# A change to a kernel

A Trainium2 kernel in raw Bass. Each change is traced through the code before it is run; then its result is given, and at the end why.

## The inputs

From the reference program:

~~~python
D_MODEL = 1024
BATCH = 1
SEQ = 1024
DEPTH = 1
DEC_BATCH = 8
DEC_SEQ = 4
PAST_LEN = 4096
PAGE_SIZE = 128
POOL_WINDOWS = (2, 4, 8, 16)
N_POOL_GROUPS = len(POOL_WINDOWS)
POOL_WIDTH = D_MODEL // 2
POOL_GROUP = POOL_WIDTH // N_POOL_GROUPS
POOL_HIST = max(POOL_WINDOWS) - 1
ATTN_GROUPS = ((128, 1), (512, 4), (2048, 16))
N_ATTN_GROUPS = len(ATTN_GROUPS)
HEAD_DIM = 64
HEADS_PER_GROUP = D_MODEL // 256
GROUP_WIDTH = HEADS_PER_GROUP * HEAD_DIM
ROPE_THETA = 10000.0
QB = 128
D_FF = 11 * D_MODEL // 4
CONV_W = 3
RMS_EPS = 1e-6
GATE_OFF = POOL_WIDTH + 3 * N_ATTN_GROUPS * GROUP_WIDTH
IN_WIDTH = GATE_OFF + 2 * D_MODEL
kernel_name = 'hybrid_pool_dilated_attn_convffn_step'
_drawn_inputs = setup_inputs
def setup_inputs(seed: int = 0) -> dict:
    key = jax.random.key(seed)
    ks = iter(jax.random.split(key, 32))
    def nrm(shape, scale):
        return scale * jax.random.normal(next(ks), shape, jnp.float32)
    wb = [min(w, PAST_LEN) for w, _ in ATTN_GROUPS]
    kvs = (DEPTH, DEC_BATCH)
    hd = (HEADS_PER_GROUP, HEAD_DIM)
    return {
        'x_prompt': nrm((BATCH, SEQ, D_MODEL), 1.0),
        'x_sample': nrm((DEC_BATCH, DEC_SEQ, D_MODEL), 1.0),
        'state_pool': nrm((DEPTH, DEC_BATCH, POOL_HIST, POOL_WIDTH), 1.0),
        'cache_k_w128': nrm(kvs + (wb[0],) + hd, 1.0),
        'cache_v_w128': nrm(kvs + (wb[0],) + hd, 1.0),
        'cache_k_w512': nrm(kvs + (wb[1],) + hd, 1.0),
        'cache_v_w512': nrm(kvs + (wb[1],) + hd, 1.0),
        'cache_k_w2048': nrm(kvs + (wb[2],) + hd, 1.0),
        'cache_v_w2048': nrm(kvs + (wb[2],) + hd, 1.0),
        'state_ffn_conv': nrm((DEPTH, DEC_BATCH, CONV_W - 1, 2 * D_FF), 1.0),
        'norm_mix_pre': 1.0 + nrm((DEPTH, D_MODEL), 0.05),
        'norm_mix_post': 1.0 + nrm((DEPTH, D_MODEL), 0.05),
        'norm_ffn_pre': 1.0 + nrm((DEPTH, D_MODEL), 0.05),
        'norm_ffn_post': 1.0 + nrm((DEPTH, D_MODEL), 0.05),
        'w_in': nrm((DEPTH, D_MODEL, IN_WIDTH), D_MODEL ** -0.5),
        'b_gate': nrm((DEPTH, 2 * D_MODEL), 0.1),
        'pool_w': nrm((DEPTH, N_POOL_GROUPS, POOL_GROUP, POOL_GROUP), POOL_GROUP ** -0.5),
        'pool_scale': 1.0 + nrm((DEPTH, POOL_WIDTH), 0.1),
        'w_branch_pool': nrm((DEPTH, POOL_WIDTH, D_MODEL), POOL_WIDTH ** -0.5),
        'w_branch_attn': nrm((DEPTH, GROUP_WIDTH, D_MODEL), GROUP_WIDTH ** -0.5),
        'w_out': nrm((DEPTH, D_MODEL, D_MODEL), D_MODEL ** -0.5),
        'ffn_w_up': nrm((DEPTH, D_MODEL, 2 * D_FF), D_MODEL ** -0.5),
        'ffn_conv_w': nrm((DEPTH, CONV_W, 2 * D_FF), CONV_W ** -0.5),
        'ffn_conv_b': nrm((DEPTH, 2 * D_FF), 0.02),
        'ffn_w_down': nrm((DEPTH, D_FF, D_MODEL), D_FF ** -0.5),
    }
def setup_inputs(seed=0):
    import zlib
    import numpy as np
    out = dict(_drawn_inputs(seed))
    spreads = {}
    factors = {'ffn_conv_b': 3.542}
    for name, (base, spread) in spreads.items():
        noise = np.random.default_rng([zlib.crc32(name.encode()), seed]).standard_normal(out[name].shape)
        drawn = base * np.exp(spread * noise) if base else spread * noise
        out[name] = __import__('jax').numpy.asarray(drawn.astype(out[name].dtype))
    for name, factor in factors.items():
        out[name] = (out[name] * factor).astype(out[name].dtype)
    return out
~~~

## The kernel

This version passes the check below. Parts that the changes do not touch are left out, as marked.

~~~python
from contextlib import ExitStack
import numpy as np
import concourse.bass as bass
from concourse import mybir
F32 = mybir.dt.float32
F32R = mybir.dt.float32r
ALU = mybir.AluOpType
ACT = mybir.ActivationFunctionType
AX_X = mybir.AxisListType.X
P = 128
D = 1024
KC = D // P
TP = 1024
NB, NT = 8, 4
TS = NB * NT
T = TP + TS
PAST = 4096
NH, DH = 4, 64
GW = NH * DH
# ... lines 20 to 22 left out
QKV = 3 * GW
POOLS = (2, 4, 8, 16)
PW = 512
# ... lines 26 to 28 left out
FC = F // P
SCALE = DH ** -0.5
EPS = 1e-6
NTILE = 9
LAST = T - P
OWN = P - TS
# ... lines 35 to 61 left out
def build(nc, io):
    ctx = ExitStack()
    with ctx:
# ... lines 65 to 67 left out
        def at(offset):
            place = [base + offset]
            def sb(name, shape, dt=F32):
                t = nc.alloc_sbuf_tensor_at(name, shape, dt, offset=place[0])
                place[0] += -(-4 * int(np.prod(shape[1:])) // 64) * 64
                assert place[0] <= nc.sbuf_usable_end, name
                return t
            sb.end = lambda: place[0] - base
            return sb
        sb = at(0)
# ... lines 78 to 83 left out
        eps = sb("eps", [P, 1])
# ... lines 85 to 87 left out
        ss = sb("ss", [P, 2, NTILE])
        rms = sb("rms", [P, 2, NTILE])
        rstd = sb("rstd", [P, 2, NTILE])
# ... lines 91 to 105 left out
        hT_hi = sb("hT_hi", [P, KC, T], F32R)
        hT_lo = sb("hT_lo", [P, KC, T], F32R)
        V = sb.end()
        sb = at(V)
        xnat = sb("xnat", [P, NTILE, D])
        X_END = sb.end()
        hn = [sb(f"hn{s}", [P, D]) for s in range(2)]
        gb = sb("gb", [P, D])
        junk = sb("junk", [P, D])
# ... lines 115 to 117 left out
        sb = at(V)
# ... lines 119 to 126 left out
        sb = at(N_END)
# ... lines 128 to 130 left out
        sb = at(V)
# ... lines 132 to 145 left out
        sb = at(SAMPLES)
# ... lines 147 to 149 left out
        Y = X_END
        sb = at(Y)
        poolT_hi = sb("poolT_hi", [P, 4, T], F32R)
        poolT_lo = sb("poolT_lo", [P, 4, T], F32R)
# ... lines 154 to 156 left out
        sb = at(Y)
        sga = sb("sga", [P, KC, T])
        assert SAMPLES >= Z
        EW = 16 + TP + NB * 20
        sb = at(V)
# ... lines 162 to 172 left out
        assert sb.end() <= Y
        sb = at(V)
# ... lines 175 to 178 left out
        an = sb("an", [P, NTILE - 1, GW])
# ... lines 180 to 184 left out
        assert sb.end() <= Y
        sb = at(V)
        attnT_hi = sb("attnT_hi", [P, 2, T], F32R)
        attnT_lo = sb("attnT_lo", [P, 2, T], F32R)
        wo_stage = [sb(f"wo_stage{k}", [P, D]) for k in range(4)]
        assert sb.end() <= Y
        sb = at(Y)
        mg_hi = [sb(f"mg_hi{s}", [P, KC, P], F32R) for s in range(2)]
        mg_lo = [sb(f"mg_lo{s}", [P, KC, P], F32R) for s in range(2)]
# ... lines 194 to 207 stand in the diff
        cacc = [[sb(f"cacc{s}{j}", [P, T]) for j in range(3)] for s in range(2)]
        cgel = sb("cgel", [P, T])
        cact = [sb(f"cact{s}", [P, T]) for s in range(2)]
        chist = sb("chist", [P, 2, P])
        ctail = [sb(f"ctail{s}", [P, 2 + 2 * NB]) for s in range(2)]
        cnat = sb("cnat", [2 + 2 * NB, 2, P])
        sb = at(HT)
        wd_stage = [sb(f"wd_stage{s}", [P, D]) for s in range(2)]
        wd_hi = [sb(f"wd_hi{s}", [P, D], F32R) for s in range(2)]
        wd_lo = [sb(f"wd_lo{s}", [P, D], F32R) for s in range(2)]
# ... lines 218 to 220 left out
        gfin = sb("gfin", [P, D])
        fjunk = sb("fjunk", [P, D])
        ytmp = [sb(f"ytmp{s}", [P, D]) for s in range(2)]
        assert sb.end() <= V
        PS = ctx.enter_context(nc.psum_tensor("PS", [P, 8, 512], F32))
        zs = nc.dram_tensor("zs", (NG, T, QKV), F32, kind="Internal").ap()
        os_ = nc.dram_tensor("os", (NG, TP, OW), F32, kind="Internal").ap()
# ... lines 228 to 241 left out
        def rows_of(dram, g, i, u):
# ... lines 243 to 245 left out
            if g == 1:
                v = dram[1, 0:TP].rearrange("(n p r) c -> n r p c", p=P, r=4)
# ... lines 248 to 257 left out
        eps_set = sem("eps_set")
        par_turned = sem("par_turned")
        par_done = sem("par_done")
        x_in = [sem(f"x_in{n}") for n in range(3)]
        gain_in = sem("gain_in")
        ss_done = sem("ss_done")
        rms_done = [sem(f"rms_done{n}") for n in range(2)]
        rstd_done = [sem(f"rstd_done{n}") for n in range(2)]
        hn_ready = [sem(f"hn_ready{n}") for n in range(2)]
        ht_turned = [sem(f"ht_turned{n}") for n in range(2)]
        ht_hi = [sem(f"ht_hi{n}") for n in range(2)]
        ht_done = [sem(f"ht_done{n}") for n in range(2)]
# ... lines 270 to 308 left out
        p_out_lo = sem("p_out_lo")
        pw_split = sem("pw_split")
        p_nat = sem("p_nat")
        sig_done = sem("sig_done")
        merge_done = sem("merge_done")
# ... lines 314 to 345 left out
        o_x2 = sem("o_x2")
# ... lines 347 to 371 left out
        PAIR_GP, PAIR_GA, PAIR_BA, PAIR_UP = 2, 10, 14, 15
# ... lines 373 to 377 left out
        def _(sp):
            def load_x(sems, waits=None):
                sp.dma_start(xnat[:, 0:4, :], xp[0:512].rearrange("(n p) d -> p n d", p=P)).then_inc(sems[0], 16)
                sp.dma_start(xnat[:, 4:8, :], xp[512:1024].rearrange("(n p) d -> p n d", p=P)).then_inc(sems[1], 16)
                sp.dma_start(xnat[0:OWN, 8, :], xp[LAST:TP]).then_inc(sems[2], 16)
                sp.dma_start(xnat[OWN:P, 8, :], xs).then_inc(sems[2], 16)
            load_x(x_in)
            sp.dma_start(gb[:, :], io["norm_mix_pre"][0].partition_broadcast(P)).then_inc(gain_in, 16)
# ... lines 386 to 396 left out
            def load_qw_group(g):
                c0 = g * QKV + PW
# ... lines 399 to 414 left out
            with sp.Fori(0, 2) as i:
                for m, (u, g) in enumerate(UNITS):
                    sp.wait_ge(a_pv, i * NU + (m + (4 if g == 2 else 1)))
                    for part, rows in rows_of(zs, g, i, u):
                        sp.dma_start(qkv[g][u % SLOTS[g]][part, :], rows).then_inc(qkv_in[g][u % SLOTS[g]], 16)
# ... lines 420 to 446 left out
            def load_gated(c):
                q = c * 2 + 2 * (PAIR_GP - GATE // P)
# ... lines 449 to 457 left out
            sp.wait_ge(p_out_lo, 4)
            sp.wait_ge(p_nat, 1)
            load_rows(0)
            with sp.Fori(GATE // P + 1, GATE // P + KC) as c:
                load_gated(c)
                load_rows(c - GATE // P)
            with sp.Fori((GATE + D) // (2 * P), (GATE + 2 * D) // (2 * P)) as c:
                q = c * 2 + 2 * (PAIR_GA - (GATE + D) // (2 * P))
# ... lines 466 to 477 left out
                if k >= 4:
                    sp.wait_ge(wo_lo_done, k - 3)
                sp.dma_start(wo_stage[k % 4][:, :], w_out[:, k, :]).then_inc(qw_in[k % 4], 16)
            sp.wait_ge(wo_lo_done, KC)
# ... lines 482 to 488 stand in the diff
                q = f * 2 + 2 * PAIR_UP
                load_tw(q, 0, w_up[:, :, bass.ds(f * P, P)], KC)
                load_tw(q + 1, 1, w_up[:, :, bass.ds(f * P + F, P)], KC)
            def load_history(f):
# ... lines 493 to 499 left out
            with sp.Fori(0, NB) as b:
# ... lines 501 to 506 left out
            with sp.Fori(2 * NB, FC - 1) as f:
# ... lines 508 to 511 left out
            sp.dma_start(gfin[:, :], io["norm_ffn_post"][0].partition_broadcast(P)).then_inc(gain_in, 16)
            for s in range(2):
                sp.wait_ge(act_out[s], 16 * FC // 2)
            for G in range(3):
                c0 = 3 * P * G
                wide = min(3 * P, T - c0)
                with sp.Fori(0, FC // 2) as i:
                    for s in range(2):
# ... lines 520 to 523 left out
                        sp.dma_start(as_stage[s][:, 0:wide], acts[bass.ds(f * P, P), c0:c0 + wide]).then_inc(wd_in[s], 16)
# ... lines 525 to 530 left out
        def _(pool):
            pool.memset(eps[:, :], EPS).then_inc(eps_set, 1)
            def store_qkv(g):
                for n in range(NTILE):
                    part = slice(OWN, P) if n == 8 else slice(0, P)
                    rows = slice(TP, T) if n == 8 else slice(n * P, n * P + P)
                    pool.wait_ge(rope_done, g * 9 + (n + 1 + 3))
                    pool.dma_start(zs[bass.ds(g, 1), rows, 0:2 * GW].rearrange("a p c -> (a p) c"),
                                   zr[n % 3][part, :]).then_inc(zr_out[n % 3], 16)
                for n in range(NTILE):
                    part = slice(OWN, P) if n == 8 else slice(0, P)
                    rows = slice(TP, T) if n == 8 else slice(n * P, n * P + P)
                    pool.wait_ge(vr_ready, g * 9 + (n + 1 + 3))
                    pool.dma_start(zs[bass.ds(g, 1), rows, 2 * GW:QKV].rearrange("a p c -> (a p) c"),
                                   vr[n % 3][part, :]).then_inc(vr_out[n % 3], 16)
# ... lines 546 to 552 left out
            with pool.Fori(0, 2) as i:
                for m in range(NU + 3):
                    if m < NU:
# ... lines 556 to 558 left out
                        pool.tensor_tensor(qb[s][:, :, :], k, qb[s][:, :, :], ALU.mult).then_inc(s_prod, 1)
                    if m >= 3:
                        u, g = UNITS[m - 3]
                        pool.wait_ge(a_out, i * NU + (m - 2 + 3))
                        for part, rows in rows_of(os_, g, i, u):
                            pool.dma_start(rows, ost[g][u % 2][part, :]).then_inc(ost_out[g][u % 2], 16)
            def state(dst, src):
                pool.dma_start(dst, src).then_inc(state_out, 16)
            for g, (w, _) in enumerate(WINDOWS):
                keep = min(w, TP)
                for a, name in ((1, "k"), (2, "v")):
                    state(outs[name, g, "p"][0], zs[g, TP - keep:TP, a * GW:(a + 1) * GW])
                    state(outs[name, g, "s"][:, w - NT:w, :],
                          zs[g, TP:T, a * GW:(a + 1) * GW].rearrange("(b t) c -> b t c", t=NT))
# ... lines 573 to 578 left out
            pool.wait_ge(ht_done[1], 9 + 2)
            pool.memset(chist[:, :, :], 0.0).then_inc(chist_clear, 1)
            with pool.Fori(0, FC // 2) as i:
# ... lines 582 to 591 left out
            for n in range(NTILE):
                pool.wait_ge(y_ready, n + 1)
                dst, part = (ys, slice(OWN, P)) if n == 8 else (yp[n * P:n * P + P], slice(0, P))
                pool.dma_start(dst, ytmp[n % 2][part, :]).then_inc(y_out[n % 2], 16)
        @block.tensor
        def _(pe):
            def credit(s, n):
                pe.nop().then_inc(s, n)
            for s in ht_turned:
# ... lines 601 to 604 left out
            credit(o_mm, 2)
            credit(wd_used, 2)
            def turn_tiles(u, tiles):
                def tile(n, s):
# ... lines 609 to 615 stand in the diff
                    for s in range(2):
                        tile(i * 2 + s, s)
                tile(8, 0)
            pe.wait_ge(const_in, 16 * 10)
            pe.transpose(PS[:, 6, 0:NPAR_A], par_a[:, :], ident[0:NPAR_A, 0:NPAR_A])
            pe.transpose(PS[:, 6, NPAR_A:NPAR_A + NPAR_B], par_b[:, :], ident[0:NPAR_B, 0:NPAR_B]).then_inc(par_turned, 1)
            turn_tiles(0, hn)
            def project(g, w_hi, w_lo, width, first, bank, free, done):
                for n in range(NTILE):
                    t0 = LAST if n == 8 else n * P
                    pe.wait_ge(free, g * 9 + (n + 1))
                    for k in range(KC):
                        if n == 0:
                            pe.wait_ge(qw_lo, g * 16 + (first + k + 1 + 4))
                        for j, (x, w) in enumerate(((hT_hi, w_hi), (hT_hi, w_lo), (hT_lo, w_hi))):
                            last = pe.matmul(PS[:, bank + n % 3, 0:width], x[:, k, t0:t0 + P], w[:, k, :],
                                             start=(k == 0 and j == 0), stop=(k == KC - 1 and j == 2))
                    last.then_inc(done, 1)
            pe.wait_ge(ht_done[0], 9 + 2)
            with pe.Fori(0, NG) as g:
# ... lines 636 to 690 left out
            def channels(pair, s, kc, x_hi, x_lo, free, copied):
                pe.wait_ge(tw_lo_done, pair * 2 + (s + 1 + 2))
                pe.wait_ge(free, copied)
                for k in range(kc):
                    for j, (w, x) in enumerate(((tw_hi, x_hi), (tw_hi, x_lo), (tw_lo, x_hi))):
                        for b in range(NBLK):
                            last = pe.matmul(PS[:, 3 * s + b, 0:BW], w[s][:, k, :], x[:, k, b * BW:(b + 1) * BW],
                                             start=(k == 0 and j == 0), stop=(k == kc - 1 and j == 2))
                last.then_inc(tp_done[s], 1)
# ... lines 700 to 711 left out
            channels(0, 0, KC, hT_hi, hT_lo, p_out_lo, 0)
# ... lines 713 to 717 left out
            channels(0, 1, KC, hT_hi, hT_lo, p_out_lo, 0)
# ... lines 719 to 721 left out
            last.then_inc(s_turned, 1)
            pe.wait_ge(pw_split, 2)
            map_pooled(0)
            channels(1, 0, KC, hT_hi, hT_lo, p_out_lo, 1)
# ... lines 726 to 739 stand in the diff
                        if g == 0:
                            rows = sPT[:, 0, :].rearrange("p (b t h) -> p b t h", t=NT, h=NH)[:, bass.ds(j, 1), :, h]
                            out = PS[0:DH, 6, 0:P].rearrange("p (b t h) -> p b t h", t=NT, h=NH)[:, bass.ds(j, 1), :, h]
                            last = pe.matmul(out.rearrange("p b t -> p (b t)"), vt[0][:, 0, h * DH:(h + 1) * DH],
                                             rows.rearrange("p b t -> p (b t)"), start=True, stop=True)
                            continue
                        for t in range(NT):
                            r = j * (NT * NH) + (t * NH + h)
# ... lines 748 to 754 stand in the diff
                for x in range(2):
                    for c in range(2):
                        last = pe.transpose(PS[:, 7, (2 * x + c) * P:(2 * x + c + 1) * P],
                                            an[:, 2 * i + x, c * P:(c + 1) * P], ident[:, :])
                last.then_inc(c_turned, 1)
            def attn_gates(i):
                channels(i + PAIR_GA, 0, KC, hT_hi, hT_lo, sig_done, i + (KC + 1))
                turn_attn(i)
                channels(i + PAIR_GA, 1, KC, hT_hi, hT_lo, sga_done, i + 1)
            pe.wait_ge(merge_done, KC + 1)
# ... lines 765 to 776 left out
            pe.wait_ge(sig_done, KC + 4 + 1)
            pe.wait_ge(sga_done, 4 + 1)
            for j in range(KC):
                s, bank = j // 4, 3 * (j % 2)
# ... lines 781 to 783 left out
                for k in range(2):
                    for n, (w, x) in enumerate(((tw_hi, attnT_hi), (tw_hi, attnT_lo), (tw_lo, attnT_hi))):
                        for b in range(NBLK):
                            last = pe.matmul(PS[:, bank + b, 0:BW], w[s][:, 4 * k + j % 4, :], x[:, k, b * BW:(b + 1) * BW],
# ... lines 788 to 792 left out
            pe.wait_ge(merge_done, 2 * KC + 1)
            def out_tile(n, s, first=False):
                pe.wait_ge(mg_done, n + 1)
                pe.wait_ge(o_x2, n + 1)
# ... lines 797 to 808 left out
            pe.wait_ge(o_x2, 9 + 2)
            turn_tiles(1, hn2)
            pe.wait_ge(ht_done[1], 9 + 2)
# ... lines 812 to 829 left out
            with pe.Fori(2, FC) as f:
# ... lines 831 to 835 left out
            for G in range(3):
                tiles = [(3 * G + x, (3 * G + x) % 4, x * P if 3 * G + x < 8 else LAST - 6 * P) for x in range(3)]
                def chunk(i, s, first, last):
                    q = i * 2 + (G * FC + s)
                    pe.wait_ge(wd_lo_done, q + 1 + 2)
                    for n, pair, t0 in tiles:
                        if first and n >= 4:
                            pe.wait_ge(f_free, n - 3)
                        for j, (x, w) in enumerate(((as_hi, wd_hi), (as_hi, wd_lo), (as_lo, wd_hi))):
                            for b in range(2):
                                mm = pe.matmul(PS[:, 2 * pair + b, :], x[s][:, t0:t0 + P], w[s][:, b * 512:(b + 1) * 512],
# ... lines 847 to 851 left out
                with pe.Fori(0, FC // 2 - 1) as i:
# ... lines 853 to 856 left out
        def _(act):
            def credit(s, n):
                act.nop().then_inc(s, n)
            credit(ss_done, 1)
            credit(sig_done, 1)
# ... lines 862 to 864 left out
            credit(a_qkT, 2)
            credit(a_exp, 2)
            credit(a_pT_lo, 1)
            def split_turned(u, tiles=None):
# ... lines 869 to 875 stand in the diff
                        n = i * 2 + s
                        tile(n, s, n * P, 0)
                tile(8, 0, TP, OWN)
# ... lines 879 to 896 stand in the diff
                act.wait_ge(qw_in[k % 4], g * 64 + 16 * (2 * part + k // 4 + 1))
                if k == 0:
                    act.wait_ge(used, g * 9 + part)
                act.activation(dst[:, k, :], qw_stage[k % 4][:, 0:width], ACT.Copy).then_inc(qw_hi, 1)
            def project(g, more):
                for n in range(NTILE):
# ... lines 903 to 907 left out
                for n in range(NTILE):
# ... lines 909 to 918 left out
            with act.Fori(0, NG - 1) as g:
# ... lines 920 to 926 left out
            def exps(i, m):
                u, g = UNITS[m]
                lo = blocks_of(u, g)[0][1] * P
                act.wait_ge(a_negm, i * NU + (m + 1))
                for h in range(NH):
                    last = act.activation(Pm[m % 2][:, h, lo:2 * P], Sm[m % 2][:, h, lo:2 * P], ACT.Exp,
                                          bias=negm[m % 2][:, h:h + 1], scale=SCALE,
                                          accum_out=ost[g][u % 2][:, GW + NH + h:GW + NH + h + 1])
# ... lines 935 to 950 left out
            def split_tw(pair, s, kc):
                act.wait_ge(tw_in[s], pair * 16 + 16)
                act.wait_ge(tp_done[s], pair)
                act.activation(tw_hi[s][:, 0:kc, :], tw_stage[s][:, 0:kc, :], ACT.Copy).then_inc(tw_hi_done, 1)
# ... lines 955 to 969 left out
            def pool_scaled(m):
                act.wait_ge(p_mm, m + 1)
                act.activation(poolT_hi[:, m, :], PS[:, 3 * (m % 2):3 * (m % 2) + 3, 0:BW], ACT.Copy,
                               scale=pscale[:, m:m + 1]).then_inc(p_out_hi, 1)
# ... lines 974 to 979 left out
            act.activation(P_[:, :], S_[:, :], ACT.Exp, bias=snm[:, 0:1], scale=SCALE, accum_out=sden[:, 0:1]).then_inc(s_exp, 1)
# ... lines 981 to 992 left out
            def gate(j, last):
                nxt = (PAIR_GA, KC) if last else (j + (PAIR_GP + 1), 4)
                split_tw(nxt[0], 0, KC)
                act.wait_ge(tp_done[0], j + (PAIR_GP + 1))
                act.wait_ge(merge_done, j + 1)
                act.activation(sg[:, :], PS[:, 0:3, 0:BW], ACT.Sigmoid, bias=bgate[:, bass.ds(j, 1)]).then_inc(sig_done, 1)
                split_tw(nxt[0], 1, nxt[1])
                act.wait_ge(c_diff, j + 1)
                act.activation(ce[:, :, :], cd[:, :, :], ACT.Exp, scale=SCALE).then_inc(c_exp, 1)
# ... lines 1002 to 1004 left out
            def attn_gates(i, last):
                for a, done in enumerate((sig_done, sga_done)):
                    split_tw(i + (PAIR_GA + 1), a, KC)
                    act.wait_ge(tp_done[a], i + (PAIR_GA + 1))
                    act.activation(sga[:, bass.ds(i * 2 + a, 1), :].rearrange("p a (b t) -> p (a b) t", b=NBLK),
                                   PS[:, 3 * a:3 * a + 3, 0:BW], ACT.Sigmoid,
                                   bias=bgate[:, bass.ds(i * 2 + (a + KC), 1)]).then_inc(done, 1)
# ... lines 1012 to 1016 left out
            act.wait_ge(merge_done, KC + 1)
            act.wait_ge(s_pv, NG * NB + 3)
            act.wait_ge(c_done, 8 + 1)
            with act.Fori(0, 3) as i:
# ... lines 1021 to 1023 left out
            act.activation(attnT_hi[:, :, TP:T], PS[:, 7, 0:2 * TS].rearrange("p (c t) -> p c t", c=2), ACT.Copy).then_inc(c_hi, 1)
# ... lines 1025 to 1027 left out
            act.wait_ge(merge_done, 2 * KC + 1)
            def split_merged(n, s, t0):
                act.wait_ge(o_mm, n + 1)
                act.activation(mg_hi[s][:, :, :], merged[:, :, bass.ds(t0, P)], ACT.Copy).then_inc(mg_hi_done, 1)
            def post_norm(n, s):
                act.wait_ge(o_mm, n + 1 + 2)
                act.wait_ge(ss_done, n + 9 + 1)
                act.activation(pjunk[:, :], PS[:, 2 * s:2 * s + 2, :].rearrange("p b n -> p (b n)"), ACT.Square,
                               accum_out=pss[:, 0, bass.ds(n, 1)]).then_inc(o_ss, 1)
                act.wait_ge(o_ss, n + 1)
                act.activation(prms[:, 0, bass.ds(n, 1)], pss[:, 0, bass.ds(n, 1)], ACT.Sqrt, bias=eps[:, 0:1],
                               scale=1.0 / D).then_inc(o_rms, 1)
                act.wait_ge(o_x2, n + 1 + 2)
                act.activation(pjunk[:, :], xnat[:, bass.ds(n, 1), :].rearrange("p a d -> p (a d)"), ACT.Square,
                               accum_out=ss[:, 1, bass.ds(n, 1)]).then_inc(ss_done, 1)
            split_merged(0, 0, 0)
            with act.Fori(0, 3) as i:
                split_merged(i * 2 + 1, 1, (i * 2 + 1) * P)
# ... lines 1046 to 1060 stand in the diff
                for a in range(2):
                    if not last:
                        split_tw(f + (PAIR_UP + 1), a, KC)
                    act.wait_ge(tp_done[a], f + (PAIR_UP + 1))
                    act.wait_ge(conv_done[a], f)
                    act.wait_ge(ctail_t, f)
                    act.activation(cext[a][:, 2:2 + 2 * BW], PS[:, 3 * a:3 * a + 2, 0:BW], ACT.Copy)
                    act.activation(cext[a][:, 2 + 2 * BW:2 + TP], PS[:, 3 * a + 2, 0:BW - TS], ACT.Copy)
                    act.activation(cext[a][:, 2 + TP:CW_].rearrange("p (b t) -> p b t", t=6)[:, :, 2:6],
# ... lines 1070 to 1074 left out
                    act.activation(cacc[a][0][:, :], PS[:, 3 * a:3 * a + 3, 0:BW], ACT.Identity,
                                   scale=taps[2][:, bass.ds(f + a * FC, 1)], bias=cb[:, bass.ds(f + a * FC, 1)])\
# ... lines 1077 to 1085 left out
            with act.Fori(1, FC - 1) as f:
# ... lines 1087 to 1096 left out
            for G in range(3):
                with act.Fori(1, FC // 2) as i:
# ... lines 1099 to 1103 left out
                for x in range(3):
# ... lines 1105 to 1110 left out
                    act.activation(fjunk[:, :], PS[:, 2 * pair:2 * pair + 2, :].rearrange("p b n -> p (b n)"), ACT.Square,
                                   accum_out=pss[:, 1, n:n + 1]).then_inc(o_ss, 1)
                    act.wait_ge(o_ss, 9 + n + 1)
                    act.activation(prms[:, 1, n:n + 1], pss[:, 1, n:n + 1], ACT.Sqrt, bias=eps[:, 0:1],
                                   scale=1.0 / D).then_inc(o_rms, 1)
        @block.vector
        def _(dve):
            def credit(s, n):
                dve.nop().then_inc(s, n)
            credit(ht_done[0], 2)
            credit(ht_done[1], 2)
# ... lines 1122 to 1125 left out
            credit(tw_lo_done, 2)
            credit(c_lo, 1)
            credit(s_sum, 2)
            credit(merge_done, 1)
# ... lines 1130 to 1160 stand in the diff
                dve.tensor_tensor(lo[:, k, :], qw_stage[k % 4][:, 0:width], hi[:, k, :].bitcast(F32),
                                  ALU.subtract).then_inc(qw_lo, 1)
            def project(g, more):
                for n in range(NTILE):
# ... lines 1165 to 1169 left out
                    dve.tensor_tensor(rt1[:, :].rearrange("p (h c) -> p h c", c=32),
                                      z[:, :].rearrange("p (h c) -> p h c", c=32),
                                      rope[:, n:n + 1, 0:32].to_broadcast([P, 16, 32]), ALU.mult).then_inc(rope_part, 1)
                    halves = z[:, :].rearrange("p (h a c) -> p h a c", a=2, c=32)
                    rot = rt2[:, :].rearrange("p (h a c) -> p h a c", a=2, c=32)
                    for a in range(2):
                        dve.tensor_tensor(rot[:, :, a, :], halves[:, :, 1 - a, :],
                                          rope[:, n:n + 1, 32 + 32 * a:64 + 32 * a].to_broadcast([P, 8, 32]),
                                          ALU.mult).then_inc(rope_part, 1)
# ... lines 1179 to 1189 left out
            with dve.Fori(0, NG - 1) as g:
# ... lines 1191 to 1252 left out
            def low_tw(pair, s, kc):
                dve.wait_ge(tw_hi_done, pair * 2 + (s + 1))
                dve.tensor_tensor(tw_lo[s][:, 0:kc, :], tw_stage[s][:, 0:kc, :], tw_hi[s][:, 0:kc, :].bitcast(F32),
                                  ALU.subtract).then_inc(tw_lo_done, 1)
# ... lines 1257 to 1262 left out
            dve.tensor_tensor(pw_lo[:, :, :], pw_stage[:, :, :], pw_hi[:, :, :].bitcast(F32), ALU.subtract).then_inc(pw_split, 1)
            dve.memset(pext[:, 0:16], 0.0).then_inc(p_step, 1)
            dve.memset(pext[:, 16 + TP:EW].rearrange("p (b t) -> p b t", t=20)[:, :, 0:1], 0.0).then_inc(p_step, 1)
# ... lines 1266 to 1270 left out
            def pool_tile(m):
# ... lines 1272 to 1283 left out
                dve.scalar_tensor_tensor(zp[:, TP:T].rearrange("p (b t) -> p b t", t=NT), tail[0], 1.0 / w, tail[1],
                                         ALU.mult, ALU.subtract).then_inc(p_zp, 1)
                dve.wait_ge(p_hi, m + 1)
                dve.tensor_tensor(zp_lo[:, :], zp[:, :], zp_hi[:, :].bitcast(F32), ALU.subtract).then_inc(p_lo, 1)
            def pool_scaled(m):
                dve.wait_ge(p_out_hi, m + 1)
                dve.scalar_tensor_tensor(poolT_lo[:, m, :].rearrange("p (b t) -> p b t", b=NBLK),
                                         PS[:, 3 * (m % 2):3 * (m % 2) + 3, 0:BW], pscale[:, m:m + 1],
                                         poolT_hi[:, m, :].rearrange("p (b t) -> p b t", b=NBLK).bitcast(F32),
                                         ALU.mult, ALU.subtract).then_inc(p_out_lo, 1)
# ... lines 1294 to 1307 left out
            dve.tensor_scalar(snm[:, :], smx[:, :], -SCALE, None, ALU.mult).then_inc(s_negm, 1)
# ... lines 1309 to 1321 left out
            def gated(j, last):
# ... lines 1323 to 1325 left out
                dve.wait_ge(sig_done, j + 1 + 1)
                dve.wait_ge(tp_done[1], j + (PAIR_GP + 1))
                dve.tensor_tensor(merged[:, bass.ds(j, 1), :].rearrange("p a (b t) -> p (a b) t", b=NBLK), PS[:, 3:6, 0:BW],
                                  sg[:, :].rearrange("p (b t) -> p b t", b=NBLK), ALU.mult).then_inc(merge_done, 1)
            NSTEP = 10
            def combine(n):
# ... lines 1332 to 1348 left out
                for g in range(NG):
                    part = dve.tensor_tensor(cnum[:, g, :].rearrange("p (h d) -> p h d", d=DH),
# ... lines 1351 to 1366 left out
            def low_attn(i):
                low_tw(i + (PAIR_GA + 1), 0, KC)
                dve.wait_ge(c_hi, i + 1)
                lo, hi = (x[:, :, bass.ds(i * (2 * P), 2 * P)].rearrange("p c (x t) -> p c x t", x=2)
                          for x in (attnT_lo, attnT_hi))
                dve.tensor_tensor(lo, PS[:, 7, :].rearrange("p (x c t) -> p c x t", x=2, c=2), hi.bitcast(F32),
                                  ALU.subtract).then_inc(c_lo, 1)
                low_tw(i + (PAIR_GA + 1), 1, KC)
            with dve.Fori(0, 3) as i:
# ... lines 1376 to 1378 left out
            dve.tensor_scalar(oacc[:, :], oacc[:, :], srd[:, 0:1], None, ALU.mult).then_inc(s_oT, 1)
            low_attn(3)
            dve.wait_ge(c_hi, 4 + 1)
            dve.tensor_tensor(attnT_lo[:, :, TP:T], PS[:, 7, 0:2 * TS].rearrange("p (c t) -> p c t", c=2),
                              attnT_hi[:, :, TP:T].bitcast(F32), ALU.subtract).then_inc(c_lo, 1)
            dve.wait_ge(sig_done, KC + 4 + 1)
            dve.wait_ge(sga_done, 4 + 1)
            def add_gated(j):
                dve.wait_ge(ba_used, j + 1)
                dve.tensor_tensor(merged[:, j, :], merged[:, j, :], sga[:, j, :], ALU.add).then_inc(merge_done, 1)
            for j in range(KC):
# ... lines 1390 to 1394 left out
                dve.tensor_tensor(g, PS[:, 3 * (j % 2):3 * (j % 2) + 3, 0:BW], g, ALU.mult).then_inc(ba_used, 1)
# ... lines 1396 to 1398 left out
                dve.tensor_tensor(wo_lo[:, j, :], wo_stage[j % 4][:, :], wo_hi[:, j, :].bitcast(F32), ALU.subtract)\
                   .then_inc(wo_lo_done, 1)
            add_gated(KC - 1)
            dve.wait_ge(merge_done, 2 * KC + 1)
            def low_merged(n, s, t0):
                dve.wait_ge(mg_hi_done, n + 1)
                dve.tensor_tensor(mg_lo[s][:, :, :], merged[:, :, bass.ds(t0, P)], mg_hi[s][:, :, :].bitcast(F32),
                                  ALU.subtract).then_inc(mg_done, 1)
            def residual(n, s):
                dve.wait_ge(o_rms, n + 1)
                dve.reciprocal(prstd[:, 0, bass.ds(n, 1)], prms[:, 0, bass.ds(n, 1)]).then_inc(o_step, 1)
                dve.wait_ge(o_step, n * 2 + 1)
                dve.wait_ge(o_x2, n + 2)
                row = xnat[:, bass.ds(n, 1), :].rearrange("p a d -> p (a d)")
                dve.scalar_tensor_tensor(ptmp[:, :], PS[:, 2 * s:2 * s + 2, :].rearrange("p b n -> p (b n)"),
                                         prstd[:, 0, bass.ds(n, 1)], gpost[:, :], ALU.mult, ALU.mult).then_inc(o_step, 1)
# ... lines 1415 to 1421 stand in the diff
            with dve.Fori(0, 3) as i:
                low_merged(i * 2 + 1, 1, (i * 2 + 1) * P)
# ... lines 1424 to 1437 stand in the diff
            def samples(x, width):
                return x.rearrange("p (b t) -> p b t", t=width)
            def conv(f, last):
                for a in range(2):
                    if not last:
                        low_tw(f + (PAIR_UP + 1), a, KC)
                    e, acc = cext[a], cacc[a]
                    if a == 0:
                        dve.wait_ge(chist_t, f + 1)
                        for x in range(2):
                            edge = dve.tensor_copy(samples(cext[x][:, 2 + TP:CW_], 6)[:, :, 0:2],
# ... lines 1449 to 1454 left out
                    for j, (tap, lag) in enumerate(((1, 1), (0, 0))):
                        w = taps[tap][:, bass.ds(f + a * FC, 1)]
                        dve.scalar_tensor_tensor(acc[j + 1][:, 0:TP], e[:, lag:lag + TP], w, acc[j][:, 0:TP], ALU.mult, ALU.add)
                        ins = dve.scalar_tensor_tensor(samples(acc[j + 1][:, TP:T], NT), samples(e[:, 2 + TP:CW_], 6)[:, :, lag:lag + NT],
                                                       w, samples(acc[j][:, TP:T], NT), ALU.mult, ALU.add)
# ... lines 1460 to 1464 left out
            def up(i, s, last=False):
# ... lines 1466 to 1470 left out
                dve.tensor_tensor(cact[s][:, :], cgel[:, :], cacc[1][2][:, :], ALU.mult).then_inc(act_ready, 1)
            up(0, 0)
            up(0, 1)
            with dve.Fori(1, FC // 2 - 1) as i:
# ... lines 1475 to 1478 left out
            dve.wait_ge(gain_in, 64)
            def low_down(G, q, s):
# ... lines 1481 to 1483 left out
                dve.tensor_tensor(as_lo[s][:, 0:wide], as_stage[s][:, 0:wide], as_hi[s][:, 0:wide].bitcast(F32),
                                  ALU.subtract).then_inc(wd_lo_done, 1)
            for s in range(2):
                low_down(0, s, s)
            for G in range(3):
# ... lines 1489 to 1494 left out
                for x in range(3):
# ... lines 1496 to 1498 left out
                    dve.reciprocal(prstd[:, 1, n:n + 1], prms[:, 1, n:n + 1]).then_inc(f_step, 1)
                    dve.wait_ge(f_step, n + 1)
                    dve.wait_ge(y_out[n % 2], 16 * (n // 2))
                    dve.scalar_tensor_tensor(ytmp[n % 2][:, :], PS[:, 2 * pair:2 * pair + 2, :].rearrange("p b n -> p (b n)"),
                                             prstd[:, 1, n:n + 1], gfin[:, :], ALU.mult, ALU.mult).then_inc(f_free, 1)
                    dve.wait_ge(f_free, n + 1)
                    dve.tensor_tensor(ytmp[n % 2][:, :], ytmp[n % 2][:, :], xnat[:, n, :], ALU.add).then_inc(y_ready, 1)
# ... lines 1506 to 1521 left out
~~~

## The check

Each version is built for the chip and then run in the instruction-level simulator with its race detector on. The run must end, and the outputs must be finite and agree with the reference within bounds. A version can fail by a data race, a semaphore race, a deadlock, NaN or inf, wrong values, a read of memory that it has not written, or a refusal by the build. The simulator fills memory that was never written with NaN and refuses most reads of bytes that still belong to an earlier tile.

## Change 1, to the kernel above

~~~diff
--- before.py
+++ after.py
@@ -194,14 +194,13 @@
         gpost = sb("gpost", [P, D])
         pjunk = sb("pjunk", [P, D])
         ptmp = sb("ptmp", [P, D])
+        gb2 = sb("gb2", [P, D])
         assert sb.end() <= Z
         sb = at(HT)
         wo_hi = sb("wo_hi", [P, KC, D], F32R)
         wo_lo = sb("wo_lo", [P, KC, D], F32R)
         assert sb.end() <= V
-        sb = at(Y)
-        hn2 = [sb(f"hn2{s}", [P, D]) for s in range(2)]
-        gb2 = sb("gb2", [P, D])
+        hn2 = [at(Y + 4 * D * (1 + 2 * s))(f"hn2{s}", [P, D]) for s in range(2)]
         CW_ = 2 + TP + NB * 6
         sb = at(Y)
         cext = [sb(f"cext{s}", [P, CW_]) for s in range(2)]
@@ -482,7 +481,6 @@
             sp.wait_ge(merge_done, 2 * KC + 1)
             load_x(x_in)
             sp.dma_start(gpost[:, :], io["norm_mix_post"][0].partition_broadcast(P)).then_inc(gain_in, 16)
-            sp.wait_ge(o_x2, 9 + 2)
             sp.dma_start(gb2[:, :], io["norm_ffn_pre"][0].partition_broadcast(P)).then_inc(gain_in, 16)
             ch = io["state_ffn_conv"][0].rearrange("b i (a f p) -> (b i) f a p", a=2, p=P)
             def load_up(f):
@@ -609,7 +607,7 @@
                     pe.wait_ge(hn_ready[u], n + 1)
                     pe.wait_ge(ht_done[u], n + 1)
                     for c in range(KC):
-                        last = pe.transpose(PS[:, 2 * s + c // 4, (c % 4) * P:(c % 4 + 1) * P],
+                        last = pe.transpose(PS[:, 4 * u + 2 * s + c // 4, (c % 4) * P:(c % 4 + 1) * P],
                                             tiles[s][:, c * P:(c + 1) * P], ident[:, :])
                     last.then_inc(ht_turned[u], 1)
                 with pe.Fori(0, 4) as i:
@@ -726,14 +724,15 @@
             map_pooled(1)
             channels(1, 1, KC, hT_hi, hT_lo, p_out_lo, 2)
             map_pooled(2)
+            pe.wait_ge(p_out_lo, 3)
+            channels(PAIR_GP, 0, KC, hT_hi, hT_lo, sig_done, 1)
             map_pooled(3)
             pe.wait_ge(s_pT_out, 1)
             for m in range(4):
                 last = pe.transpose(PS[0:HIST + TS, 7, m * P:(m + 1) * P], ptail[:, m, :], ident[:, :])
             last.then_inc(pool_hist_t, 1)
             pe.wait_ge(p_out_lo, 4)
-            with pe.Fori(0, KC) as j:
-                channels(j + PAIR_GP, 0, KC, hT_hi, hT_lo, sig_done, j + 1)
+            def weigh_cached(j):
                 for g in range(NG):
                     pe.wait_ge(sv_in[g], j * 16 + 16)
                     for h in range(NH):
@@ -748,7 +747,12 @@
                             last = pe.matmul(PS[0:DH, 6, bass.ds(r + g * P, 1)], vt[g][:, t, h * DH:(h + 1) * DH],
                                              sPT[:, g, bass.ds(r, 1)], start=True, stop=True)
                     last.then_inc(s_pv, 1)
+            channels(PAIR_GP, 1, 4, poolT_hi, poolT_lo, merge_done, 1)
+            weigh_cached(0)
+            with pe.Fori(1, KC) as j:
+                channels(j + PAIR_GP, 0, KC, hT_hi, hT_lo, sig_done, j + 1)
                 channels(j + PAIR_GP, 1, 4, poolT_hi, poolT_lo, merge_done, j + 1)
+                weigh_cached(j)
             def turn_attn(i):
                 pe.wait_ge(c_done, 2 * i + 2 + 1)
                 pe.wait_ge(c_lo, i + 1)
@@ -869,7 +873,7 @@
                 def tile(n, s, t0, c0):
                     act.wait_ge(ht_turned[u], n + 1 + 2)
                     act.activation(hT_hi[:, :, bass.ds(t0, P - c0)],
-                                   PS[:, 2 * s:2 * s + 2, :].rearrange("p b (c t) -> p (b c) t", t=P)[:, :, c0:P],
+                                   PS[:, 4 * u + 2 * s:4 * u + 2 * s + 2, :].rearrange("p b (c t) -> p (b c) t", t=P)[:, :, c0:P],
                                    ACT.Copy).then_inc(ht_hi[u], 1)
                 with act.Fori(0, 4) as i:
                     for s in range(2):
@@ -879,18 +883,15 @@
             act.wait_ge(par_turned, 1)
             act.activation(cols[:, :], PS[:, 6, 0:NPAR_A + NPAR_B], ACT.Copy).then_inc(par_done, 1)
             act.wait_ge(par_done, 1)
-            for lo, hi, landed, count_ in ((0, 4, x_in[0], 16), (4, 8, x_in[1], 16)):
+            act.wait_ge(eps_set, 1)
+            for lo, hi, landed, count_ in ((0, 4, x_in[0], 16), (4, 8, x_in[1], 16), (8, 9, x_in[2], 32)):
                 act.wait_ge(landed, count_)
-                with act.Fori(lo, hi) as n:
+                for n in range(lo, hi):
                     act.wait_ge(ss_done, n + 1)
-                    act.activation(junk[:, :], xnat[:, bass.ds(n, 1), :].rearrange("p a d -> p (a d)"), ACT.Square,
-                                   accum_out=ss[:, 0, bass.ds(n, 1)]).then_inc(ss_done, 1)
-            act.wait_ge(x_in[2], 32)
-            act.wait_ge(ss_done, 8 + 1)
-            act.activation(junk[:, :], xnat[:, 8, :], ACT.Square, accum_out=ss[:, 0, 8:9]).then_inc(ss_done, 1)
-            act.wait_ge(ss_done, 9 + 1)
-            act.wait_ge(eps_set, 1)
-            act.activation(rms[:, 0, :], ss[:, 0, :], ACT.Sqrt, bias=eps[:, 0:1], scale=1.0 / D).then_inc(rms_done[0], 1)
+                    act.activation(junk[:, :], xnat[:, n, :], ACT.Square, accum_out=ss[:, 0, n:n + 1]).then_inc(ss_done, 1)
+                act.wait_ge(ss_done, hi + 1)
+                act.activation(rms[:, 0, lo:hi], ss[:, 0, lo:hi], ACT.Sqrt, bias=eps[:, 0:1], scale=1.0 / D)\
+                   .then_inc(rms_done[0], 1)
             split_turned(0)
             def split_qw(g, k, part):
                 width, dst, used = ((2 * GW, wqk_hi, qk_done), (GW, wv_hi, v_done))[part]
@@ -1046,15 +1047,17 @@
                 post_norm(i * 2, 0)
                 split_merged(i * 2 + 2, 0, (i * 2 + 2) * P)
                 post_norm(i * 2 + 1, 1)
+            split_tw(PAIR_UP, 0, KC)
+            split_tw(PAIR_UP, 1, KC)
             split_merged(7, 1, 7 * P)
             post_norm(6, 0)
             split_merged(8, 0, LAST)
             post_norm(7, 1)
+            act.wait_ge(ss_done, 17 + 1)
+            act.activation(rms[:, 1, 0:8], ss[:, 1, 0:8], ACT.Sqrt, bias=eps[:, 0:1], scale=1.0 / D).then_inc(rms_done[1], 1)
             post_norm(8, 0)
             act.wait_ge(ss_done, 18 + 1)
-            act.activation(rms[:, 1, :], ss[:, 1, :], ACT.Sqrt, bias=eps[:, 0:1], scale=1.0 / D).then_inc(rms_done[1], 1)
-            split_tw(PAIR_UP, 0, KC)
-            split_tw(PAIR_UP, 1, KC)
+            act.activation(rms[:, 1, 8:9], ss[:, 1, 8:9], ACT.Sqrt, bias=eps[:, 0:1], scale=1.0 / D).then_inc(rms_done[1], 1)
             split_turned(1)
             act.wait_ge(ht_done[1], 9 + 2)
             def up(f, last):
@@ -1130,31 +1133,33 @@
             credit(c_done, 1)
             credit(o_x2, 2)
             credit(wd_lo_done, 2)
-            def scale_and_split(u, tiles, gain):
-                dve.wait_ge(rms_done[u], 1)
-                dve.reciprocal(rstd[:, u, :], rms[:, u, :]).then_inc(rstd_done[u], 1)
-                dve.wait_ge(rstd_done[u], 1)
-                dve.wait_ge(gain_in, 32 * u + 16)
-                def scale(n, s):
-                    dve.wait_ge(ht_turned[u], n + 1)
-                    dve.scalar_tensor_tensor(tiles[s][:, :], xnat[:, bass.ds(n, 1), :].rearrange("p a d -> p (a d)"),
-                                             rstd[:, u, bass.ds(n, 1)], gain[:, :], ALU.mult, ALU.mult)\
-                       .then_inc(hn_ready[u], 1)
-                def low(n, s, t0, c0):
-                    dve.wait_ge(ht_hi[u], n + 1)
-                    hi = hT_hi[:, :, bass.ds(t0, P - c0)].bitcast(F32)
-                    dve.tensor_tensor(hT_lo[:, :, bass.ds(t0, P - c0)],
-                                      PS[:, 2 * s:2 * s + 2, :].rearrange("p b (c t) -> p (b c) t", t=P)[:, :, c0:P],
-                                      hi, ALU.subtract).then_inc(ht_done[u], 1)
-                scale(0, 0)
-                with dve.Fori(0, 4) as i:
-                    n = i * 2
-                    scale(n + 1, 1)
-                    low(n, 0, n * P, 0)
-                    scale(n + 2, 0)
-                    low(n + 1, 1, n * P + P, 0)
-                low(8, 0, TP, OWN)
-            scale_and_split(0, hn, gb)
+            def reciprocals(u, part, lo, hi):
+                dve.wait_ge(rms_done[u], part)
+                dve.reciprocal(rstd[:, u, lo:hi], rms[:, u, lo:hi]).then_inc(rstd_done[u], 1)
+                dve.wait_ge(rstd_done[u], part)
+            def scale(u, n, tiles, gain):
+                dve.wait_ge(ht_turned[u], n + 1)
+                dve.scalar_tensor_tensor(tiles[n % 2][:, :], xnat[:, n, :], rstd[:, u, n:n + 1], gain[:, :],
+                                         ALU.mult, ALU.mult).then_inc(hn_ready[u], 1)
+            def low(u, n):
+                t0, c0 = (TP, OWN) if n == 8 else (n * P, 0)
+                dve.wait_ge(ht_hi[u], n + 1)
+                bank = 4 * u + 2 * (n % 2)
+                dve.tensor_tensor(hT_lo[:, :, t0:t0 + P - c0],
+                                  PS[:, bank:bank + 2, :].rearrange("p b (c t) -> p (b c) t", t=P)[:, :, c0:P],
+                                  hT_hi[:, :, t0:t0 + P - c0].bitcast(F32), ALU.subtract).then_inc(ht_done[u], 1)
+            reciprocals(0, 1, 0, 4)
+            dve.wait_ge(gain_in, 16)
+            scale(0, 0, hn, gb)
+            scale(0, 1, hn, gb)
+            for n in range(NTILE):
+                low(0, n)
+                if n == 1:
+                    reciprocals(0, 2, 4, 8)
+                if n == 5:
+                    reciprocals(0, 3, 8, 9)
+                if n + 2 < NTILE:
+                    scale(0, n + 2, hn, gb)
             def low_qw(g, k, part):
                 width, hi, lo = ((2 * GW, wqk_hi, wqk_lo), (GW, wv_hi, wv_lo))[part]
                 dve.wait_ge(qw_hi, g * 16 + (8 * part + k + 1))
@@ -1415,7 +1420,7 @@
                 dve.wait_ge(o_step, n * 2 + 2)
                 dve.tensor_tensor(row, row, ptmp[:, :], ALU.add).then_inc(o_x2, 1)
             low_merged(0, 0, 0)
-            dve.wait_ge(gain_in, 32)
+            dve.wait_ge(gain_in, 48)
             dve.wait_ge(x_in[0], 32)
             dve.wait_ge(x_in[1], 32)
             dve.wait_ge(x_in[2], 64)
@@ -1424,14 +1429,22 @@
                 residual(i * 2, 0)
                 low_merged(i * 2 + 2, 0, (i * 2 + 2) * P)
                 residual(i * 2 + 1, 1)
+            low_tw(PAIR_UP, 0, KC)
+            low_tw(PAIR_UP, 1, KC)
             low_merged(7, 1, 7 * P)
             residual(6, 0)
             low_merged(8, 0, LAST)
             residual(7, 1)
+            reciprocals(1, 1, 0, 8)
+            scale(1, 0, hn2, gb2)
+            scale(1, 1, hn2, gb2)
             residual(8, 0)
-            low_tw(PAIR_UP, 0, KC)
-            low_tw(PAIR_UP, 1, KC)
-            scale_and_split(1, hn2, gb2)
+            for n in range(NTILE):
+                low(1, n)
+                if n == 5:
+                    reciprocals(1, 2, 8, 9)
+                if n + 2 < NTILE:
+                    scale(1, n + 2, hn2, gb2)
             dve.wait_ge(ht_done[1], 9 + 2)
             for a in range(2):
                 dve.memset(cext[a][:, 0:2], 0.0)
~~~

### Trace

1. The hunks in order.
 - Allocation: `gb2` follows `ptmp` in the Y group; `hn2[s]` goes to `Y + 4*D*(1+2s)`.
 - Sync queue: `wait_ge(o_x2, 9 + 2)` before the `gb2` load is dropped.
 - PE `turn_tiles`: banks become `4*u + 2*s + c//4`.
 - PE gates: `channels(PAIR_GP, 0, ...)` moves before `map_pooled(3)`; the cached-value matmuls become `weigh_cached(j)`, after `channels(.., 1)`; trip 0 is peeled.
 - ACT `split_turned`: same bank change.
 - ACT first norm: sums unrolled, one Sqrt per part (0:4, 4:8, 8:9), `rms_done[0]` reaching 3.
 - ACT second norm: `split_tw(PAIR_UP, ..)` moves earlier; Sqrt in 0:8 and 8:9.
 - DVE: `scale_and_split` becomes `reciprocals`, `scale`, `low`.
 - DVE second norm: `gain_in` 48, `low_tw` earlier, two scales before `residual(8)`.

2. Space and addresses. Each `mg_*` takes 8*128*4 = 4096 bytes: `mg_hi0` Y+0, `mg_hi1` Y+4096, `mg_lo0` Y+8192, `mg_lo1` Y+12288. Then `gpost` 16384, `pjunk` 20480, `ptmp` 24576, `gb2` 28672, ending at 32768. The definition of Z is left out. `poolT_hi` and `poolT_lo` alone end at Y+33792, and `sga` has the same size. If Z is their end or later, the assert holds with 1024 bytes to spare. `hn2[0]` lies on `mg_hi1` and `hn2[1]` on `mg_lo1`.

3. Can `hn2` overwrite a merged tile still being read? Slot 1 is last used by tile 7. `residual(7, 1)` waits `o_rms` 8, which follows `post_norm(7)`, which waits `act.wait_ge(o_mm, n + 1 + 2)`, so output tile 7's matmuls are complete. `scale(1, 0)` and `scale(1, 1)` come after `residual(7, 1)`. Tile 8 uses slot 0, at Y+0 and Y+8192, which neither `hn2` buffer touches. Closed.

4. Is the earlier `gb2` load safe? Its bytes lie under `sga` and `poolT_lo`. The sync queue waits `merge_done` 2*KC+1 = 17: credit 1, eight from `gated`, eight from `add_gated`. That covers the last `sga` read, and the `poolT` matmuls precede the gated results. `gpost` and `gb2` may now be in flight together on `gain_in`. The Trainium skill's DMA page warns that an intermediate count does not show which transfer landed; `dve.wait_ge(gain_in, 48)` is the full total (16+16+16), and `gfin` comes later, at 64. Closed by that line.

5. What else did the removed `o_x2` wait hold? Next are `load_up` and `load_history`. The body of `load_tw` is left out. Its staging buffer was already in use while `merged` and `sga` were live, and it must coexist with `xnat` and hT in the up phase, so an early fill meets no new neighbour on the printed lines. `load_history` is left out. The plain candidate is `chist`, which the pool clears after `ht_done[1]` 9+2 with a `chist_clear` increment; a load ordered behind that clear is still late enough. That wait is not printed, so a risk stays here.

6. First norm counts. `ss_done` has credit 1. After n=0..3 it is 5, matching `wait_ge(ss_done, hi + 1)`; then 9, then 10. `rms_done[0]` goes 1, 2, 3. All three Sqrts depend only on input loads, `eps_set` and `par_turned` (PE transposes that wait only for `const_in`), and precede `split_turned(0)`, so DVE waiting for part 2 at n==1 cannot form a cycle. DVE order: reciprocals 0:4, scale 0, 1; low 0, scale 2; low 1, reciprocals 4:8, scale 3; low 2, scale 4; low 5, reciprocals 8:9, scale 7; low 6, scale 8. Every column of `rstd` is made before its use, and `wait_ge(rstd_done[u], part)` covers the same-engine read.

7. Tile handshakes. `scale(n)` waits `ht_turned` n+1. ACT's `n + 1 + 2` for the same tile implies credit 2, so scales 0 and 1 start free and scale 2 needs tile 0 turned. PE tile n waits `ht_done` n+1 with credit 2, so tile 2 needs `low(0)`. `low(8)` covers hT columns 1024:1056 and PSUM columns 96:128, as before.

8. Banks for u=1: slot 0 uses 4, 5 and slot 1 uses 6, 7 in PE, ACT and DVE alike. Output tiles read by `post_norm` and `residual` use banks 0-3. The branch-attention matmuls used banks 0-5, and their DVE reads precede `merge_done` 17. After the turn, PE waits `ht_done[1]` 11 before `channels` reuses 4 and 5. Closed.

9. Second norm order. `post_norm(7)` brings `ss_done` to 1+9+8 = 18, meeting `17 + 1`. It needed `o_x2` 10, which is `residual(7)`, placed before `reciprocals(1, 1, 0, 8)` on DVE. ACT's first Sqrt precedes `post_norm(8)`, so DVE gets its part, scales two tiles, then runs `residual(8)`. That lets `post_norm(8)` finish, `ss_done` reach 19 and `rms_done[1]` reach 2, awaited after `low(1, 5)`. No cycle. DVE's reads of `xnat` follow ACT's reads through `rms_done`, which also orders them after the residual writes. PE still waits `o_x2` 11 before turning, so hT may replace `wo_hi` and `wo_lo` safely.

10. Earlier `split_tw(PAIR_UP, ..)`. It waits `tp_done` 15, pairs 0 to 14, finished before the output tiles, and `tw_in`, fed by the sync queue without `o_x2` now. ACT's `post_norm(5)` and DVE's `residual(5)` precede the moved calls on their queues, and DVE's `low_tw` needs only `tw_hi_done`. With the old wait kept this would have locked up; the removed line closes it. The up-phase buffers over `hn2` and `gb2` start after `ht_done[1]` 11.

11. Gate move. `map_pooled(2)` fills banks 0-2; ACT then DVE read them up to `p_out_lo` 3, which PE now awaits. `channels(PAIR_GP, 0)` then writes 0-2, while `map_pooled(3)` uses 3-5. It needs `tw_lo_done` 2*2+1+2 = 7. Do ACT and DVE issue pair 2, slot 0, before blocking on `pool_scaled(3)`? If they did not, PE would wait for ever. The calls are left out (ACT's and DVE's lines around the pooled tiles), as is the first `load_gated`. Besides their load (`tw_in[0]`), its weights need only `tp_done[0]` 2, which `channels(1, 0)` supplies well before. No printed line shows a cycle.

12. `weigh_cached`. For j=0, `channels(PAIR_GP, 1)` follows `p_out_lo` 4, so `poolT` and banks 3-5 are ready. Bank 6 is written after `s_pT_out` as before. At j=1 the sync queue does `load_gated` before `load_rows(1)`, and PE does both `channels` before `weigh_cached(1)`. Matching order; at j=7 the `s_pv` total is unchanged, 24 increments. Integer indices for the peeled trip are ordinary slices.

13. The riskiest printed access is `hn2` over slot 1 of the merged tiles, closed by `act.wait_ge(o_mm, n + 1 + 2)` through `o_rms`. Remaining doubt is in unseen lines: the order of `split_tw(PAIR_GP, 0)` against `pool_scaled(3)` (a deadlock if wrong), then the guard in `load_history` (a data race). The printed lines show no fault, so a pass is forecast.

Verdict before the run: it passes the check (chance of passing: 77 in 100).

### Result

The version passed the check.

## Why change 1 passed

A near version failed with a semaphore race:

~~~text
SemaphoreRace: DVE (I-7693) waits for semaphore $107 gain_in >= 32, which can be met by SP (I-911) (incremented it to 32) and also by SP (I-912) (incremented it to 48): on hardware the wait may pass after either.
~~~

From that version to this one:

~~~diff
--- before.py
+++ after.py
@@ -1421,5 +1421,5 @@
                 dve.tensor_tensor(row, row, ptmp[:, :], ALU.add).then_inc(o_x2, 1)
             low_merged(0, 0, 0)
-            dve.wait_ge(gain_in, 32)
+            dve.wait_ge(gain_in, 48)
             dve.wait_ge(x_in[0], 32)
             dve.wait_ge(x_in[1], 32)
@@ -1437,5 +1437,4 @@
             residual(7, 1)
             reciprocals(1, 1, 0, 8)
-            dve.wait_ge(gain_in, 48)
             scale(1, 0, hn2, gb2)
             scale(1, 1, hn2, gb2)
~~~

The change drops the sync queue's `sp.wait_ge(o_x2, 9 + 2)`, so the `gpost` and `gb2` loads go out back to back, both with `then_inc(gain_in, 16)`. `gb` had already brought `gain_in` to 16, so these two take it to 48, and nothing now stands between them.

The near version still waited for 32 before the residuals. Its message says that wait can be met by I-911 (to 32) and also by I-912 (to 48). The ids follow each other and the values match the `gpost` and `gb2` loads, so these are likely the pair. The rule comes from the message: a wait must not be one that an increment it did not count can also meet, unless that increment is ordered after the wait or after the increments the wait counted. The Trainium skill's DMA page gives the hardware ground: with two DMAs sharing a semaphore, one's early engine completions can fill the other's count.

The passing version waits `dve.wait_ge(gain_in, 48)`, the sum of all three loads. `gfin`, the fourth, is ordered after DVE's wait for 48 through the sync queue's own waits in the up phase, so 48 means that `gpost` and `gb2` have both landed. The same wait serves `scale(1, 0, hn2, gb2)`, so the later wait could go. In the kernel before the change, `o_x2` 11 held the `gb2` load back until all nine residuals, which themselves followed the wait for 32.

The trace in hindsight. The forecast was right. Step 4 decided it: both loads in flight on `gain_in`, and 48 as the full total 16+16+16. The recount agrees for `merge_done` 17, `ss_done` 18 and 19, `s_pv` 24 and the 32768 bytes of the Y group. Step 2 supposed the value of Z; step 5 supposed the bodies of `load_tw` and `load_history`; step 11 left open the order of pair 2's weight split against `pool_scaled(3)`. The pass settles these three for the simulator: the build accepted the space, and neither a race at the history load nor a deadlock appeared. Step 13 ranked `hn2` as the riskiest access, while the near version broke at the `gain_in` wait.

To carry over. When a wait between two DMAs that increment one semaphore is removed, check every consumer's threshold on it: it should be the count reached once every load that can then be in flight has landed, earlier loads included (here 16+16+16, not the 32 of the two in flight), since an intermediate count can be met by either; a load ordered after the wait, or after the increments that the wait counts, may be left out of the count.
